# A change to a kernel

A Trainium2 kernel in raw Bass. Each change is traced through the code before it is run; then its result is given, and at the end why.

## The inputs

From the reference program:

~~~python
D_MODEL = 1024
BATCH = 1
SEQ = 256
DEPTH = 1
EPS = 1e-6
NEG = -1e30
A_HEADS = 8
A_KV_HEADS = 2
A_HEAD_DIM = 64
WINDOW = 128
BLOCK = 128
N_BUCKETS = 32
MAX_DISTANCE = 128
B_HEADS = 8
Q_LORA = 384
KV_LORA = 256
NOPE_DIM = 64
ROPE_DIM = 32
V_DIM = 64
ROPE_THETA = 10000.0
A_WIDTH = A_HEADS * A_HEAD_DIM
B_WIDTH = B_HEADS * V_DIM
MIX_WIDTH = A_WIDTH + B_WIDTH
IN_SPLITS = (A_WIDTH, A_KV_HEADS * A_HEAD_DIM, A_KV_HEADS * A_HEAD_DIM, Q_LORA, KV_LORA, ROPE_DIM)
IN_WIDTH = sum(IN_SPLITS)
N_EXPERTS = 16
EXPERT_FF = 1024
CAPACITY_FACTOR = 2
DEPTH_2 = 2
N_MIXERS = 2
S5_GROUP = 16
S5_GROUPS = D_MODEL // S5_GROUP
S5_STATE = 64
S5_CHUNK = 128
DT_MIN = 1e-3
DT_MAX = 1e-1
FOX_HEADS = 16
FOX_HEAD_DIM = D_MODEL // FOX_HEADS
Q_BLOCK = 128
FGATE_B_LO = 2.0
FGATE_B_HI = 6.0
D_FF = 2816
CONV_W = 3
N_S5 = (DEPTH_2 + 1) // 2
N_FOX = DEPTH_2 // 2
_drawn_inputs = setup_inputs
def setup_inputs(seed=0):
    out = dict(first_inputs(seed))
    for name, value in second_inputs(seed + 1).items():
        if name != "x":
            out[name + "_2"] = value
    return out
def setup_inputs(seed=0):
    import zlib
    import numpy as np
    out = dict(_drawn_inputs(seed))
    spreads = {}
    factors = {'a_sink': 8.0,
     'norm_g_2': 8.0,
     'ada_b_2': 5.599,
     's5_lam_re_2': 64.0,
     's5_lam_im_2': 64.0,
     's5_log_dt_2': 64.0,
     's5_b_re_2': 64.0,
     's5_b_im_2': 64.0,
     's5_c_re_2': 64.0,
     's5_c_im_2': 64.0,
     'ffn_conv_b_2': 8.0,
     'final_g_2': 32.78}
    for name, (base, spread) in spreads.items():
        noise = np.random.default_rng([zlib.crc32(name.encode()), seed]).standard_normal(out[name].shape)
        drawn = base * np.exp(spread * noise) if base else spread * noise
        out[name] = __import__('jax').numpy.asarray(drawn.astype(out[name].dtype))
    for name, factor in factors.items():
        out[name] = (out[name] * factor).astype(out[name].dtype)
    return out
~~~

## The kernel

This version passes the check below. Parts that the changes do not touch are left out, as marked.

~~~python
from contextlib import ExitStack
import concourse.bass as bass
import numpy as np
from concourse import mybir
F32 = mybir.dt.float32
I32 = mybir.dt.int32
F32R = mybir.dt.float32r
ALU = mybir.AluOpType
ACT = mybir.ActivationFunctionType
AX = mybir.AxisListType
ds = bass.ds
P = 128
D = 1024
T = 256
NT = T // P
NC = D // P
# ... lines 17 to 29 left out
BQ = NOPE + ROPE
# ... lines 31 to 34 left out
Z_COLS = [(0, 512), (512, 512), (1024, Z_W - 1024)]
# ... lines 36 to 45 left out
LAYERS = 4
# ... lines 47 to 82 left out
    half = BUCKETS // 2
# ... lines 84 to 98 left out
def weight_plan():
    order, slot_of, nth, before, high_slot = [], {}, {}, {}, {}
    uses, holds, at = [0] * SLOTS, [None] * SLOTS, 0
    def load(name, n=1, times=1, to=None, first=None, high=None):
        nonlocal at
        at = at if to is None else to
        first = sum(k[0] == name for k in order) if first is None else first
# ... lines 106 to 139 left out
    load("s5", 1, to=1, high=3)
    load("ada", 2, to=4)
    load("s5", 1, to=2, high=0)
    load("ada", 2, to=4)
    load("s5", 1, to=1, high=3)
    for _ in range(3):
        load("ada", 2, to=4)
    load("s5", 1, to=4, high=5)
    load("s5", 1, to=2, high=0)
# ... lines 149 to 151 left out
    load("fox", 1, to=2, high=0)
    load("ada", 1, to=1)
    load("ada", 1, to=3)
    for i in range(1, 8):
        raw, high = ((2, 0), (4, 5), (1, 3))[i % 3]
        load("fox", 1, to=raw, high=high)
# ... lines 158 to 160 left out
def released(name, i):
# ... lines 162 to 173 left out
    if name == "fox":
        return ("fox_mm", (2, 4, 6, 8, 11, 12)[i]) if i < 6 else ("foxout_mm", i - 3)
    k = int(name[-1])
# ... lines 177 to 183 stand in the diff
    order, slot_of, nth_of, before, high_slot = weight_plan()
    line_dram = nc.dram_tensor("bias_line", [AH, BANK], F32).ap()
    sums_dram = nc.dram_tensor("forget_sums", [FH, T], F32).ap()
    with ExitStack() as ctx:
# ... lines 188 to 190 left out
        def S(name):
            if name not in sems:
                sems[name] = ctx.enter_context(nc.semaphore(name))
            return sems[name]
        ps = ctx.enter_context(nc.psum_tensor("ps", [P, 8, BANK], F32))
# ... lines 196 to 199 left out
        with nc.sbuf_tensor("XH", [P, 2 * NT * D], F32) as XH:
# ... lines 201 to 203 left out
        XNr = XHr[:, 0:NT * D].rearrange("p (c t) -> p c t", c=NC)
        HT = XH[:, NT * D:2 * NT * D].rearrange("p (c t) -> p c t", c=NC)
# ... lines 206 to 213 left out
        mod = sb("mod", [P, LAYERS, 24])
        gsc = sb("gsc", [P, LAYERS, NC])
# ... lines 216 to 350 left out
        HTh, HTl = (split_part(i * NC * T, NC * T, "p (c t) -> p c t", c=NC) for i in range(2))
        at = 2 * NC * T
        uh, ul = (split_part(at + i * 4096, 4096, "p (b a n) -> p b a n", b=2, a=2) for i in range(2))
# ... lines 354 to 364 left out
        s5l, yl, y2h, y2l = low_at(S5_LOW), low_at(5 * D), low_at(14848), low_at(16896)
# ... lines 366 to 394 left out
        def apart_high(act, n, halves=(0, 1)):
            name = APART[n]
            act.wait_ge(filled_sem[slot_of[name]], filled_at(*name))
            for half in halves:
                a = slice(half * SLOT // 2, (half + 1) * SLOT // 2)
                act.activation(ringr[:, high_slot[name], a], ring[:, slot_of[name], a], ACT.Copy
                               ).then_inc(S("w_high"), 1)
        def apart_low(eng, n, half):
            name = APART[n]
            a = slice(half * SLOT // 2, (half + 1) * SLOT // 2)
            eng.wait_ge(S("w_high"), 2 * n + half + 1)
            eng.tensor_tensor(ringr[:, slot_of[name], a], ring[:, slot_of[name], a],
                              ringr[:, high_slot[name], a].bitcast(F32), ALU.subtract
                              ).then_inc(S(f"w_low{half}"), 1)
# ... lines 409 to 422 left out
        class Chain:
            def __init__(self, eng, name):
                self.eng, self.sem, self.n, self.i, self.per, self.m = eng, S(name), 0, None, 0, 0
            def __call__(self, ins):
                ins.then_inc(self.sem, 1)
                if self.i is None:
                    self.n += 1
                    self.eng.wait_ge(self.sem, self.n)
                else:
                    self.m += 1
                    self.eng.wait_ge(self.sem, self.i * self.per + (self.n + self.m))
            def mark(self, ins):
                ins.then_inc(self.sem, 1)
# ... lines 436 to 440 left out
            def wait(self, value):
                self.eng.wait_ge(self.sem, value)
# ... lines 443 to 450 left out
        def _(sp):
            for t in range(NT):
                sp.dma_start(X[:, t, :], x[0, t * P:(t + 1) * P, :]).then_inc(S(f"x{t}_loaded"), 16)
            def begin(name, i):
                for past in before[name, i]:
                    if past:
                        sem, value = released(*past)
                        sp.wait_ge(S(sem), value)
# ... lines 459 to 540 left out
        def _(pe):
            def filled(name, i, more=0):
                s = slot_of[name, i]
                pe.wait_ge(filled_sem[s], filled_at(name, i, more))
                return ring[:, s, :]
            def mm(o, l, r, a, z_, **kw):
                return pe.matmul(o, l, r, start=a, stop=z_, skip_group_check=True, **kw)
            def turn(k, t):
                for c in range(NC):
                    if c % 4 == 0:
                        pe.wait_ge(S("xn_normed" if c else "xn_first"), 2 * (k - 1) + t + 1)
                    last = pe.transpose(ps[:, TURN_BANKS[k][t][c // 4], (c % 4) * P:(c % 4) * P + P],
                                        normed_rows[k][:, t, c * P:c * P + P], ident)
                    if c % 4 == 3:
                        last.then_inc(S("xn_turned"), 1)
            def ht_ready(k):
                pe.wait_ge(S("ht_act"), k + 3)
# ... lines 558 to 563 stand in the diff
            def ada_product(n, bank=7):
                m, k = n % STEPS, SESSION_OF[n]
                _, m0, m1 = SESSIONS[k]
                w = filled("ada", n).rearrange("p (c n) -> p c n", c=NC)
                if n == 0:
                    pe.wait_ge(S("silu_c"), 1)
                elif m == m0:
                    pe.wait_ge(S("ada_copied"), k)
                    pe.wait_ge(S("ada_kept"), k)
                for c in range(NC):
                    j = c % 4
                    last = mm(ps[32 * j:32 * j + 32, bank, :], silz[:, c, STEPS - 1 - m:STEPS + 31 - m], w[:, c, :],
                              m == m0 and c < 4, m == m1 - 1 and c >= 4, tile_position=(0, 32 * j))
                last.then_inc(S("ada_mm"), 1)
            def ada_turn(k, at=0):
                pe.wait_ge(S("ada_copied"), k + 1)
                for q in range(4):
# ... lines 581 to 586 stand in the diff
                return [ringr[:, s, :].rearrange("p (c n) -> p c n", c=NC) for s in (high_slot[name, i],
                                                                                     slot_of[name, i])]
            def rows_by_parts(name, i, lh, ll, banks, sem, turned=None):
                wh, wl = parts(name, i)
                for t in range(NT):
                    for c in range(NC):
                        if turned is not None and t == 0 and c == NC // 2:
                            second_ready(turned)
                        for j, (l, w) in enumerate(((lh, wh), (ll, wh), (lh, wl))):
                            last = mm(ps[:, banks[t], :], l[:, c, t * P:t * P + P], w[:, c, :], c + j == 0,
                                      c == NC - 1 and j == 2)
                    last.then_inc(S(sem), 1)
            def features(name, i, rh, rl, banks, sem, turned=None, halves=(0, 1)):
                wh, wl = (ringr[:, s, :].rearrange("p (c n) -> p c n", c=NC) for s in (high_slot[name, i],
                                                                                      slot_of[name, i]))
                for half in halves:
                    pe.wait_ge(S(f"w_low{half}"), APART.index((name, i)) + 1)
# ... lines 604 to 613 stand in the diff
                for c in range(NC):
                    last = mm(ps[:, banks[c // 4], (c % 4) * P:(c % 4) * P + P],
                              mod[:, layer, 16 + c:17 + c].to_broadcast([P, P]), ident, True, True)
# ... lines 617 to 619 left out
            for _ in range(4):
                mm(ps[:, 7, 0:NC * (STEPS + 31)], zeros[:, 0:P], zeros, True, True)
# ... lines 622 to 624 left out
            for c in range(NC):
# ... lines 626 to 628 left out
                if c % 2:
                    last.then_inc(S("xn_turned"), 1)
            for _ in range(2):
                mm(ps[:, 7, 0:P], ident, ident, True, True)
            wz = ring[:, slot_of["w_in", 0], :].rearrange("p (c n) -> p c n", c=NC)
            pe.wait_ge(S("w_in_half"), 16)
            pe.wait_ge(S("ht_act"), 1)
            for t in range(NT):
                for c in range(NC):
# ... lines 638 to 640 left out
                    last = mm(ps[:, 4 + t, :], HT[:, c, t * P:t * P + P], wz[:, c, :], c == 0, c == 7)
                last.then_inc(S("z_mm"), 1)
                if t == 0:
                    pe.wait_ge(S("line_loaded"), 32)
                    mm(ps[0:AH, 6, 0:LINE], rb[:, :], K("onehot", BUCKETS + 1), True, True
                       ).then_inc(S("line_mm"), 1)
            for n in (1, 2):
                w = Z_COLS[n][1]
                wh, wl = (ringr[:, s, 0:NC * w].rearrange("p (c n) -> p c n", c=NC)
# ... lines 650 to 856 left out
            def rows_turn(t):
                for c in range(NC):
# ... lines 859 to 863 left out
                    if c % 2:
                        last.then_inc(S("xn_turned"), 1)
# ... lines 866 to 874 left out
            pe.wait_ge(S("ht_act"), 2)
# ... lines 876 to 916 left out
            def expert(i, b):
# ... lines 918 to 964 left out
                if tabled:
                    pe.wait_ge(S("sct_copied"), at(1, 1))
                    pe.wait_ge(S("table_ready"), i + 1)
                    for k in range(2):
                        for n in range(SL):
                            o = (k * SL + n) * S5P
                            last = mm(ps[:, 7, o:o + S5P], Bx[:, k, n, :], K("sel64"), True, True)
                    for q in range(4):
                        for k in range(2):
                            last = mm(ps[32 * q:32 * q + 32, 0, 0:SL * S5C], Bx[:, k, 0, 32 * q:32 * q + 32],
# ... lines 975 to 980 left out
                if early and b == 1:
                    pe.wait_ge(S("routed"), 5)
                    for c in range(NC):
                        if c >= 2:
                            pe.wait_ge(S("xe_copied"), 8 + c - 1)
                        gather(c, 5 + c % 2, "high", 2, NE)
                        gather(c, 5 + c % 2, "low", 2, NE)
# ... lines 988 to 996 left out
                for t in range(NT):
                    for n in range(2):
                        mm(ps[:, 2 * n + t, :], ScT[:, t * P:t * P + P], Ys[:, BANK * n:BANK * n + BANK],
# ... lines 1000 to 1002 left out
            for b in range(2):
                expert(0, b)
# ... lines 1005 to 1016 stand in the diff
            def bu(ct):
                pe.wait_ge(S("u_copied5"), 4)
# ... lines 1019 to 1021 left out
                for k in range(2):
                    for n in range(SL):
                        for q in range(4):
                            r = slice(32 * q, 32 * q + 32)
                            last = mm(ps[:, q, k * TJ:k * TJ + TJ], Bst[r, ct % 2, k, n, :],
                                      uP[r, ct, SL - 1 - n, :], n == 0, n == SL - 1, tile_position=(32 * q, 0))
                last.then_inc(S("bu_mm"), 1)
            def near(ct):
# ... lines 1030 to 1032 left out
                for n in range(SL):
                    w = (SL - n) * TJ
                    mm(ps[:, 4 + ct % 2, n * TJ:T], Kx[:, ct % 2, n, :], uT[:, ct, 0:w], n == 0, False)
            def far(ct):
                pe.wait_ge(S("st_ready"), 2 * ct + 2)
                pe.wait_ge(S("rot_out"), ct + 1)
                for n in range(SL):
                    for k in range(2):
                        for q in range(4):
                            last = mm(ps[32 * q:32 * q + 32, 4 + ct % 2, n * TJ:n * TJ + TJ],
# ... lines 1043 to 1045 left out
            def glu(i, half):
                features("s5", 2 + i, XNr, yl, (2 * i, 2 * i + 1), "glu_mm", halves=(half,))
# ... lines 1048 to 1051 left out
            ada_product(12)
            for ct in range(NC):
# ... lines 1054 to 1058 left out
                if ct + 1 < NC:
                    near(ct + 1)
                    ada_product(13 + ct)
# ... lines 1062 to 1073 left out
            for t in range(NT):
                for n in range(2):
                    b = 4 + 2 * n + t
                    wh, wl = (ringr[:, s, :].rearrange("p (c n) -> p c n", c=NC)
# ... lines 1078 to 1082 left out
                    for c in range(NC):
# ... lines 1084 to 1088 left out
                        for j, (l, w) in enumerate(((y2h, wh), (y2l, wh), (y2h, wl))):
                            last = mm(ps[:, b, :], l[:, c, a], w[:, c, :], c + j == 0, c == NC - 1 and j == 2)
                    last.then_inc(S("s5out_mm"), 1)
            def ffn(k, turned):
                def opened(b):
# ... lines 1094 to 1100 stand in the diff
                    opened(b)
                if k:
                    turn(turned, 1)
# ... lines 1104 to 1115 stand in the diff
                    pe.wait_ge(S("g_ready"), i * 2 + (NF * k + b + 1))
                    for i4 in range(4):
                        n, t = (i4 % 2, i4 // 2) if closing else (i4 // 2, i4 % 2)
                        for g, w in ((gh, dh), (gl, dh), (gh, dl)):
                            last = mm(ps[:, 4 + 2 * n + t, :], g[:, b, t * P:t * P + P],
# ... lines 1121 to 1126 left out
                def closed(b):
                    mm(ps[:, b, :], zb[0:1, 0:P], zb[0:1, :], False, True).then_inc(S("ffn_mm"), 1)
                first_ready(turned)
# ... lines 1130 to 1141 left out
            ada_product(20, 4)
            ada_product(21, 4)
            turn(3, 0)
            turn(3, 1)
            ada_product(22, 4)
            ada_product(23, 4)
            first_ready(3)
            features("fox", 0, XNr, foxl, (0, 1), "fox_mm", turned=3)
            ada_turn(5)
            for c in range(NC):
                last = mm(ps[0:FH, 4, 0:T], wf[:, c, :], HT[:, c, :], c == 0, c == NC - 1)
# ... lines 1153 to 1158 left out
            def values(n, t, bank, c0, c1):
                wh, wl = (ringr[:, s, :].rearrange("p (c n) -> p c n", c=NC)
# ... lines 1161 to 1169 left out
            def fox_out(t, n, bank, c0=0, c1=NC):
                wh, wl = (ringr[:, s, :].rearrange("p (c n) -> p c n", c=NC)
# ... lines 1172 to 1209 left out
        def _(act):
# ... lines 1211 to 1213 left out
            def warmed():
                own(act.activation(warm[:, :], ident[:, 0:1], ACT.Sqrt))
            def root(k, before, value, scratch):
                warmed()
# ... lines 1218 to 1221 left out
            def row_squares(k, t, n, sem, value):
                act.wait_ge(S(sem), value)
                a = slice(0, D) if n is None else slice(BANK * n, BANK * n + BANK)
                i = t + (n or 0)
                act.activation(normed_rows[k][:, t, a], X[:, t, a], ACT.Square, scale=float(D) ** -0.5,
                               accum_out=ss[:, i:i + 1]).then_inc(S("squares"), 1)
            def row_root(k, t0, t1):
                act.wait_ge(S("var_ready"), ROOTED[k] + (1 if t0 == 0 else 2))
                act.activation(std[:, t0:t1], ss[:, t0:t1], ACT.Sqrt).then_inc(S("std_ready"), 1)
            def row_normed(k, r, t, value):
# ... lines 1232 to 1257 stand in the diff
            def ada_keep(k, at=0):
                layer, m0, m1 = SESSIONS[k]
                act.wait_ge(S("ada_turned"), k + 1)
                act.activation(modraw[:, layer, 4 * m0:4 * m1].rearrange("p (m k) -> p k m", k=4),
                               ps[:, 7, at:at + 4 * STEPS].rearrange("p (k m) -> p k m", k=4)[:, :, m0:m1], ACT.Copy
                               ).then_inc(S("ada_kept"), 1)
            def exponentials(s):
                u, t, half, n = half_unit(s)
                act.wait_ge(S("max_ready"), s + 1)
                scale = float(BQ) ** -0.5 if 2 <= u < 4 else 1.0
                if s >= 2:
                    act.wait_ge(S("pt_turned"), 2 * s - 2)
                for h in range(4 * (s % 2), 4 * (s % 2) + 4):
                    src = score_a(h) if 2 <= u < 4 else Pex[:, h, 0:n]
                    act.activation(Pex[:, h, 0:n], src, ACT.Exp, bias=ngm[:, u, h:h + 1], scale=scale,
# ... lines 1273 to 1284 left out
            def o_scaled(k, c, a):
                act.wait_ge(S("sq_ready"), k + 1)
                for i in range(c, c + 4):
                    last = act.activation(oT[:, i, a], oT[:, i, a], ACT.Copy, scale=C("outg", i))
                    if k == 2 or i == c + 3:
                        last.then_inc(S("o_scaled"), 1)
            def win_high(n, half):
                raw, high, m = slot_of["w_in", n], high_slot["w_in", n], NC // 2 * Z_COLS[n][1]
                a = slice(half * m, half * m + m)
                act.wait_ge(filled_sem[raw], filled_at("w_in", n))
                act.activation(ringr[:, high, a], ring[:, raw, a], ACT.Copy).then_inc(S("row_w_high"), 1)
            act.wait_ge(S("cols_loaded"), 16)
            for c in range(4):
                act.wait_ge(S("xn_turned"), c // 2 + 1)
                last = act.activation(HT[:, c, :], ps[:, c // 2, (c % 2) * T:(c % 2) * T + T], ACT.Copy,
                                      scale=C("ln1", c))
            last.then_inc(S("ht_act"), 1)
            act.wait_ge(S("ht_act"), 1)
            act.activation(XNr[:, 0:4, :], HT[:, 0:4, :], ACT.Copy).then_inc(S("row_high"), 1)
            act.wait_ge(S("ht_dve"), 1)
            act.activation(XNr[:, 4:8, :], HT[:, 4:8, :], ACT.Copy).then_inc(S("row_high"), 1)
# ... lines 1306 to 1330 left out
            def qa_copied(t):
                act.wait_ge(S("qa_turned"), t + 1)
                act.activation(qTa[:, :, t * P:t * P + P], ps[:, t, :].rearrange("p (i t) -> p i t", i=4), ACT.Copy,
                               scale=aqs[:, 0:1]).then_inc(S("qa_copied"), 1)
# ... lines 1335 to 1354 left out
            act.activation(kTa[:, :], ps[:, 4, 0:T], ACT.Copy, scale=C("ak")).then_inc(S("qa_copied"), 1)
            own(act.activation(warm[:, :], ident[:, 0:1], ACT.Exp))
            for j in range(5):
                act.wait_ge(S("c_turned"), j // 2 + 1)
                act.activation(cT[:, j, :], ps[:, (5, 2, 3)[j // 2], (j % 2) * T:(j % 2) * T + T], ACT.Copy,
                               scale=C("cq", j) if j < 3 else C("ckv", j - 3)).then_inc(S("c_copied"), 1)
# ... lines 1361 to 1371 left out
            def qb_copied(g):
                act.wait_ge(S("qkb_turned"), g + 1)
                t, h = g // 2, 4 * (g % 2)
                act.activation(qTb[0:BQ, h:h + 4, t * P:t * P + P],
                               ps[0:BQ, 2 + g % 2, :].rearrange("p (h t) -> p h t", h=4), ACT.Copy,
                               scale=C("qbg")[0:BQ]).then_inc(S("qb_copied"), 1)
# ... lines 1378 to 1409 left out
            def rows_features(t):
                for c in range(4):
                    act.wait_ge(S("xn_turned"), 4 * t + 4 + c // 2 + 1)
                    last = act.activation(HT[:, c, t * P:t * P + P],
                                          ps[:, (4, 5)[c // 2], (c % 2) * T + t * P:(c % 2) * T + t * P + P], ACT.Copy,
                                          scale=C("ln2", c))
                last.then_inc(S("ht_act"), 1)
# ... lines 1417 to 1433 left out
            for t in range(NT):
                last = act.activation(lg[:, t, :], ps[:, 6, t * NE:t * NE + NE], ACT.Exp, bias=rmx[:, 1, t:t + 1],
                                      scale=rs[:, t:t + 1], accum_out=rmx[:, 2, t:t + 1])
# ... lines 1437 to 1446 left out
            def expert(i, b):
# ... lines 1448 to 1460 left out
                if isinstance(i, int) and b == 1:
                    for c in range(NC):
                        act.wait_ge(S("xe_mm"), 8 + c + 1)
                        act.activation(xeA[:, c, 2 * CAP:], ps[:, 5 + c % 2, 0:(NE - 2) * CAP], ACT.Copy,
                                       scale=C("ln2", c)).then_inc(S("xe_copied"), 1)
# ... lines 1466 to 1485 left out
            def bst(ct):
                if ct >= 2:
                    act.wait_ge(S("bu_mm"), ct - 1)
                for g in range(2):
# ... lines 1490 to 1503 stand in the diff
                bst(ct)
                cst(ct)
            for j in range(4):
# ... lines 1507 to 1511 left out
                if j == 1:
                    apart_high(act, 2, (0,))
            ada_copy(2)
            apart_high(act, 2, (1,))
            ada_keep(2)
            for ct in range(NC):
# ... lines 1518 to 1522 left out
                act.activation(HT[:, ct, :].rearrange("p (j i) -> p i j", i=SL),
# ... lines 1524 to 1529 left out
                if ct == 4:
                    act.wait_ge(S("y_copied"), 4)
                    act.activation(XNr[:, 0:4, :], HT[:, 0:4, :], ACT.Copy).then_inc(S("y_high"), 1)
                if ct in (4, 5):
                    apart_high(act, 3, (ct - 4,))
            act.wait_ge(S("y_copied"), NC)
            act.activation(XNr[:, 4:8, :], HT[:, 4:8, :], ACT.Copy).then_inc(S("y_high"), 1)
            apart_high(act, 4)
# ... lines 1538 to 1544 left out
            apart_high(act, 5)
            def ffn(k, turned, layer, roots, beside):
                def up_high(i, b, first=False):
                    ffn_filled(act, "up", k, b, i)
                    if not first:
                        act.wait_ge(S("up_mm"), i * 2 + (NF * k + b - 1))
                    act.activation(uh[:, b], ffn_raw("up", k, b).rearrange("p (a n) -> p a n", a=2), ACT.Copy
                                   ).then_inc(S("up_high"), 1)
                def down_high(i, b, first=False):
                    ffn_filled(act, "down", k, b, i)
                    if not first:
                        act.wait_ge(S("down_mm"), i * 2 + (NF * k + b - 1))
                    act.activation(dh[:, b, :], ffn_raw("down", k, b), ACT.Copy
                                   ).then_inc(S("down_high"), 1)
                warmed()
                up_high(0, 0, True)
# ... lines 1561 to 1574 stand in the diff
                act.activation(GB.rearrange("p (b n) -> p b n", b=2), ps[:, 2:4, :], ACT.Copy
                               ).then_inc(S("gate_copied"), 1)
                def tiles(i, ups, first=False):
                    for b in range(2):
# ... lines 1579 to 1584 left out
                        if b == 0:
                            down_high(i, 1, first)
                            if not ups:
                                beside()
# ... lines 1589 to 1594 left out
            ffn(0, 2, 1, 3, lambda: apart_high(act, 6, (0,)))
            warmed()
            apart_high(act, 6, (1,))
# ... lines 1598 to 1600 left out
            both_halves(3, 4, 2, XNr)
            ada_copy(5, 4)
            apart_high(act, 7)
            ada_keep(5)
            for j in range(4):
                act.wait_ge(S("fox_mm"), j + 1)
                act.activation(fqT[:, 2 * j:2 * j + 2, :], ps[:, j, :].rearrange("p (c t) -> p c t", c=2),
                               ACT.Copy, scale=float(FD) ** -0.5).then_inc(S("fq_copied"), 1)
                if j == 1:
                    apart_high(act, 8)
                    act.wait_ge(S("F_parts"), 1)
                    own(act.activation(ft[0:FH, 2, :], ft[0:FH, 1, :], ACT.Exp, scale=-1.0))
                    act.activation(ft[0:FH, 2, :], ft[0:FH, 2, :], ACT.Ln, bias=1.0).then_inc(S("f_log"), 1)
# ... lines 1614 to 1787 left out
        def _(v):
            own = Chain(v, "dve_own")
            tt, ts, stt = v.tensor_tensor, v.tensor_scalar, v.scalar_tensor_tensor
            def norm(k, scratch):
# ... lines 1792 to 1795 left out
                ts(ss[:, 0:NT], ss[:, 0:NT], 1.0 / D, EPS, ALU.mult, ALU.add).then_inc(S("var_ready"), 1)
# ... lines 1797 to 1799 left out
            def row_var(r, t):
                v.wait_ge(S("squares"), 3 * (r - 2) + (3 + 2 * t))
                if t:
                    return ts(ss[:, 1:2], ss[:, 1:2], ss[:, 2:3], EPS, ALU.add, ALU.add)
                return ts(ss[:, 0:1], ss[:, 0:1], EPS, None, ALU.add)
# ... lines 1805 to 1808 left out
            def row_normed(k, t):
                ts(normed_rows[k][:, t, BANK:D], X[:, t, BANK:D], rs[:, t:t + 1], None, ALU.mult
                   ).then_inc(S("xn_normed"), 1)
            def one_half(k, r, t):
# ... lines 1813 to 1824 stand in the diff
                v.wait_ge(S("ht_act"), 2 * k + t + 2)
                tt(low[:, 0:4, r], HT[:, 0:4, r], high[:, 0:4, r].bitcast(F32), ALU.subtract
                   ).then_inc(S("ht_low0"), 1)
            def second_low(k, t, high, low):
                r = slice(t * P, t * P + P)
# ... lines 1830 to 1844 stand in the diff
                return col.unsqueeze(2).to_broadcast(shape)
            v.wait_ge(S("cols_loaded"), 16)
            for c in range(4, 8):
                v.wait_ge(S("xn_turned"), c // 2 + 1)
                last = ts(HT[:, c, :], ps[:, c // 2, (c % 2) * T:(c % 2) * T + T], C("ln1", c), None, ALU.mult)
# ... lines 1850 to 1852 left out
            v.wait_ge(S("ht_act"), 1)
            v.wait_ge(S("ht_dve"), 1)
            for j in range(2):
                v.wait_ge(S("row_high"), j + 1)
                tt(xl[:, 4 * j:4 * j + 4, :], HT[:, 4 * j:4 * j + 4, :], XNr[:, 4 * j:4 * j + 4, :].bitcast(F32),
                   ALU.subtract).then_inc(S("row_low"), 1)
            def win_low(n, half):
                raw, high, m = slot_of["w_in", n], high_slot["w_in", n], NC // 2 * Z_COLS[n][1]
                a = slice(half * m, half * m + m)
                v.wait_ge(S("row_w_high"), 2 * n - 1 + half)
                tt(ringr[:, raw, a], ring[:, raw, a], ringr[:, high, a].bitcast(F32), ALU.subtract
# ... lines 1864 to 1866 left out
            ts(aqs[:, :], C("aq"), float(AD) ** -0.5, None, ALU.mult).then_inc(S("aqs_ready"), 1)
# ... lines 1868 to 1883 left out
            ts(ss13[:, :, 0:10], ss13[:, :, 0:10], 1.0 / AD, EPS, ALU.mult, ALU.add).then_inc(S("z_var"), 1)
# ... lines 1885 to 1899 left out
            ts(ss13[:, :, 10:13], ss13[:, :, 10:13], EPS, None, ALU.add).then_inc(S("z_var"), 1)
# ... lines 1901 to 1918 left out
            def maxima(s):
# ... lines 1920 to 1922 left out
                if not 2 <= u < 4:
                    if s >= 2:
                        v.wait_ge(S("pt_turned"), 2 * s - 2)
                    for h in range(h0, h0 + 4):
                        if u < 2:
                            bias = Lb[:, h, P * t:P * t + T][:, ::-1]
                        else:
                            bias = nf[:, 8 * half + h, 0:T] if t else nf[:, 8 * half + h, T:T + P]
# ... lines 1931 to 2013 left out
            for s in range(4):
# ... lines 2015 to 2021 left out
                if s == 1:
                    own(tt(ss24[:, :, 0:16], ss24[:, :, 0:16],
                           K("inv24")[:, 0:16].unsqueeze(1).to_broadcast([P, NT, 16]), ALU.mult))
                    ts(ss24[:, :, 0:16], ss24[:, :, 0:16], EPS, None, ALU.add).then_inc(S("qkv_var"), 1)
# ... lines 2026 to 2039 left out
            def o_var(m, b, n, a=slice(0, NT)):
                v.wait_ge(S("line_mm"), n + 2)
                ts(rso[:, m, a], ps[:, b, a], 1.0 / BANK, EPS, ALU.mult, ALU.add).then_inc(S("qkv_var"), 1)
# ... lines 2043 to 2045 left out
            def wo_added(g, sem):
# ... lines 2047 to 2049 left out
                stt(xs, ps[:, 2 + n if g < 6 else n, :], rso[:, g // 4, t:t + 1], xs, ALU.mult, ALU.add
                    ).then_inc(S(sem), 1)
# ... lines 2052 to 2088 left out
            def turned_angles():
# ... lines 2090 to 2101 left out
                ts(tk[:, 4, :], tk[:, 4, :], -1.0, PI / 2, ALU.mult, ALU.add).then_inc(S("s5_mul"), 1)
# ... lines 2103 to 2121 left out
            def rows_features(t):
                for c in range(4, 8):
                    v.wait_ge(S("xn_turned"), 4 * t + 4 + c // 2 + 1)
# ... lines 2125 to 2139 left out
            ts(ss[:, 0:NT], ss[:, 0:NT], 1.0 / D, EPS, ALU.mult, ALU.add).then_inc(S("var_ready"), 1)
# ... lines 2141 to 2210 left out
            def expert(i, b):
                def at(per, add):
                    return i * (2 * per) + (b * per + add)
                for t in range(NT):
                    e = slice(b, b + 1) if isinstance(i, int) else ds(i * 2 + b, 1)
                    last = ts(Gw[:, t, :], K("slot"), posT[:, t, e], aff[:, t, e], ALU.is_equal, ALU.mult)
# ... lines 2217 to 2231 left out
                for j, k in enumerate((0, 2, 1, 3)):
# ... lines 2233 to 2240 left out
            def add_gated(k, gb, sem, value, b, t, n):
                v.wait_ge(S(sem), value)
                a = slice(BANK * n, BANK * n + BANK)
# ... lines 2244 to 2252 stand in the diff
            def turns(ct):
                return (E[:, ct, s:s + 1, :, :].to_broadcast([P, 2, 4, TJ]) for s in range(2))
            def rotate_in(ct):
# ... lines 2256 to 2265 left out
            def y_low(j):
                v.wait_ge(S("y_high"), j + 1)
                a = slice(4 * j, 4 * j + 4)
                tt(yl[:, a, :], HT[:, a, :], XNr[:, a, :].bitcast(F32), ALU.subtract).then_inc(S("y_low"), 1)
            rotate_in(0)
            ready = driven(0)
            for ct in range(NC):
# ... lines 2273 to 2281 left out
                for s, turn in enumerate(turns(ct)):
# ... lines 2283 to 2294 left out
            apart_low(v, 3, 0)
            apart_low(v, 2, 1)
            y_low(1)
            apart_low(v, 3, 1)
            modulation(4, 1, 3)
            apart_low(v, 4, 0)
            apart_low(v, 4, 1)
            for j in range(4):
                v.wait_ge(S("glu_sig"), j + 1)
                a = slice(2 * j, 2 * j + 2)
                own(tt(uT[:, a, :], uT[:, a, :], HT[:, a, :], ALU.mult))
# ... lines 2306 to 2308 left out
            for half in range(2):
                apart_low(v, 5, half)
            v.wait_ge(S("gate_copied"), 1)
            def ffn(k, turned, layer, roots, added, beside):
                def up_low(i, b):
                    v.wait_ge(S("up_high"), i * 2 + (NF * k + b + 1))
                    tt(ul[:, b, :, :], ffn_raw("up", k, b).rearrange("p (a n) -> p a n", a=2),
                       uh[:, b, :, :].bitcast(F32), ALU.subtract).then_inc(S("up_low"), 1)
# ... lines 2317 to 2319 left out
                       ALU.subtract).then_inc(S("down_low"), 1)
                added(0, 0)
                added(0, 1)
# ... lines 2323 to 2334 stand in the diff
                up_low(0, 1)
                down_low(0, 0)
                cw, cb = COLS["convw"][0], COLS["convb"][0]
                def tiles(i, ups):
                    for b in range(2):
# ... lines 2340 to 2342 left out
                        own(ts(cv[:, b, :], apd[:, b, 0:T], w(0), pc[:, ds(i * 2 + (cb + k * NF + b), 1)],
# ... lines 2344 to 2354 left out
                        if b == 0:
                            down_low(i, 1)
                            if not ups:
                                beside()
# ... lines 2359 to 2365 left out
                v.wait_ge(S("gate_copied"), layer + 1)
# ... lines 2367 to 2370 left out
            ffn(0, 2, 1, 3, s5_added, lambda: apart_low(v, 6, 0))
# ... lines 2372 to 2384 left out
            ts(f1, f0, -1.0, None, ALU.mult).then_inc(S("F_parts"), 1)
# ... lines 2386 to 2498 left out
~~~

## The check

Each version is built for the chip and then run in the instruction-level simulator with its race detector on. The run must end, and the outputs must be finite and agree with the reference within bounds. A version can fail by a data race, a semaphore race, a deadlock, NaN or inf, wrong values, a read of memory that it has not written, or a refusal by the build. The simulator fills memory that was never written with NaN and refuses most reads of bytes that still belong to an earlier tile. The race detector takes semaphore waits and drains, with what follows from them, as order. Queue order serves between TensorE's matmuls and transposes, except in the row-tile case below; on another engine it does not order a compute instruction's write after an earlier compute instruction's read, whatever the distance. It also counts as data races, when nothing orders them, two engines on one PSUM bank and 32-partition quadrant, reads included; two matmuls from different row tiles of one tiling mode into one bank and quadrant; and two Pool instructions in which different Q7 cores both read or both write the same 16 partitions, the cores being counted from each operand's start partition. A wait on an engine's compute instruction covers its earlier compute instructions. Most reads of SBUF or PSUM bytes last written under another tensor's name are refused, padding included.

## Change 1, to the kernel above

~~~diff
--- before.py
+++ after.py
@@ -177,7 +177,7 @@
     return name[:-1] + "_low", NF * (k + 1)
 SESSIONS = [(0, 0, 6), (1, 0, 2), (1, 2, 6), (2, 0, 6), (3, 0, 2), (3, 2, 6)]
 SESSION_OF = [k for k, (_, a, b) in enumerate(SESSIONS) for _ in range(a, b)]
-TURN_BANKS = {1: ((0, 2), (1, 3)), 2: ((2, 3), (0, 1)), 3: ((2, 3), (0, 1)), 4: ((4, 5), (0, 1))}
+TURN_BANKS = {1: ((0, 2), (1, 3)), 2: ((2, 3), (0, 1)), 3: ((2, 3), (0, 5)), 4: ((4, 5), (0, 1))}
 ROOTED = {2: 2, 3: 3, 4: 5, 5: 6, 6: 8}
 def build(nc, x, cons, cols, rows, relb, wrt, wff, bf16z, w_in, w_qb, w_kvb, w_o, w_gate, w_up, w_down, ada_w,
           s5_in, s5_glu, s5_out, braw, craw, fox_in, fox_out, up0, dn0, up1, dn1, final_g, out):
@@ -558,6 +558,7 @@
                 pe.wait_ge(S("ht_dve"), k + 3)
             def first_ready(k):
                 pe.wait_ge(S("ht_act"), 2 * k + 3)
+            def low_ready(k):
                 pe.wait_ge(S("ht_low0"), 2 * k)
             def second_ready(k):
                 pe.wait_ge(S("ht_dve"), 2 * k + 3)
@@ -581,6 +582,8 @@
                     last = mm(ps[:, 7, at + STEPS * q:at + STEPS * q + STEPS], adaS[:, k % 2, q * P:q * P + P],
                               K("sel4")[:, 0:STEPS], True, True)
                 last.then_inc(S("ada_turned"), 1)
+            def highs_first(c0):
+                return [(c, j) for js in ((0, 1), (2,)) for c in range(c0, c0 + 4) for j in js]
             def parts(name, i):
                 for half in range(2):
                     pe.wait_ge(S(f"w_low{half}"), APART.index((name, i)) + 1)
@@ -604,10 +607,12 @@
                     if half and turned is not None:
                         second_ready(turned)
                     for f in range(4):
-                        for c in range(4 * half, 4 * half + 4):
-                            for j, (w, h) in enumerate(((wh, rh), (wl, rh), (wh, rl))):
-                                last = mm(ps[:, banks[f // 2], (f % 2) * T:(f % 2) * T + T],
-                                          w[:, c, f * P:f * P + P], h[:, c, :], c + j + f % 2 == 0, c == NC - 1 and j == 2)
+                        for c, j in highs_first(4 * half):
+                            if turned is not None and half + f + c == 0 and j == 2:
+                                low_ready(turned)
+                            w, h = ((wh, rh), (wl, rh), (wh, rl))[j]
+                            last = mm(ps[:, banks[f // 2], (f % 2) * T:(f % 2) * T + T],
+                                      w[:, c, f * P:f * P + P], h[:, c, :], c + j + f % 2 == 0, c == NC - 1 and j == 2)
                         if half and f % 2:
                             last.then_inc(S(sem), 1)
             def gate_rows(layer, banks):
@@ -1005,12 +1010,12 @@
             with pe.Fori(1, NE // 2) as i:
                 for b in range(2):
                     expert(i, b)
-            ada_product(8)
             turn(1, 0)
             turn(1, 1)
-            ada_product(9)
+            ada_product(8)
             first_ready(1)
             features("s5", 0, XNr, s5l, (4, 5), "u_mm", turned=1)
+            ada_product(9)
             ada_product(10)
             features("s5", 1, XNr, s5l, (6, 3), "u_mm")
             ada_product(11)
@@ -1094,7 +1099,7 @@
                     mm(ps[:, b, :], zb[0:1, 0:P], zb[0:1, :], True, False)
                 if k:
                     pe.wait_ge(S("ht_act"), 2 * turned + 2)
-                    pe.wait_ge(S("ht_wide"), 2 * turned - 1)
+                    pe.wait_ge(S("ht_high"), 2 * turned - 1)
                 for b in (4, 6, 5, 7):
                     if b == 5 and not k:
                         turn(turned, 1)
@@ -1104,12 +1109,14 @@
                 def up(i, b, first=False):
                     pe.wait_ge(S("up_low"), i * 2 + (NF * k + b + 1))
                     for a in range(2):
-                        for c in range(NC):
-                            if first and a == 0 and c == NC // 2:
+                        for c, j in highs_first(0) + highs_first(NC // 2):
+                            if first and a + c == 0 and j == 2:
+                                low_ready(turned)
+                            if first and a == 0 and c == NC // 2 and j == 0:
                                 second_ready(turned)
-                            for j, (w, h) in enumerate(((uh, HTh), (ul, HTh), (uh, HTl))):
-                                last = mm(ps[:, b, a * T:a * T + T], w[:, b, a, c * P:c * P + P], h[:, c, :],
-                                          c + j == 0, c == NC - 1 and j == 2)
+                            w, h = ((uh, HTh), (ul, HTh), (uh, HTl))[j]
+                            last = mm(ps[:, b, a * T:a * T + T], w[:, b, a, c * P:c * P + P], h[:, c, :],
+                                      c + j == 0, c == NC - 1 and j == 2)
                     last.then_inc(S("up_mm"), 1)
                 def down(i, b, closing=False):
                     pe.wait_ge(S("down_low"), i * 2 + (NF * k + b + 1))
@@ -1232,26 +1239,38 @@
                 act.wait_ge(S("rs_ready"), ROOTED[r] + value)
                 act.activation(normed_rows[k][:, t, 0:BANK], X[:, t, 0:BANK], ACT.Copy, scale=rs[:, t:t + 1]
                                ).then_inc(S("xn_first"), 1)
-            def features_in(k, t, layer, high):
+            def evicted(k, t, layer, half):
                 r = slice(t * P, t * P + P)
-                act.wait_ge(S("xn_turned"), 4 * k + 8 + 2 * t + 1)
-                for c in range(4):
-                    last = act.activation(HT[:, c, r], ps[:, TURN_BANKS[k][t][0], c * P:c * P + P], ACT.Identity,
-                                          bias=mod[:, layer, c:c + 1], scale=gsc[:, layer, c:c + 1])
+                act.wait_ge(S("xn_turned"), 4 * k + 8 + 2 * t + 1 + half)
+                for c in range(2):
+                    last = act.activation(HT[:, 4 * half + c, r], ps[:, TURN_BANKS[k][t][half], c * P:c * P + P],
+                                          ACT.Identity, bias=mod[:, layer, 4 * half + c:4 * half + c + 1],
+                                          scale=gsc[:, layer, 4 * half + c:4 * half + c + 1])
                 own(last)
-                act.activation(high[:, 0:4, r], HT[:, 0:4, r], ACT.Copy).then_inc(S("ht_act"), 1)
-            def features_high(k, t, high):
+            def high_part(k, t, half, high, wide, sem):
                 r = slice(t * P, t * P + P)
-                act.wait_ge(S("ht_wide"), 2 * (k - 1) + t + 1)
-                act.activation(high[:, 4:8, r], HT[:, 4:8, r], ACT.Copy).then_inc(S("ht_high"), 1)
-            def both_halves(k, r, layer, high):
+                act.wait_ge(S("ht_wide"), 4 * (k - 1) + wide)
+                act.activation(high[:, 4 * half:4 * half + 4, r], HT[:, 4 * half:4 * half + 4, r], ACT.Copy
+                               ).then_inc(S(sem), 1)
+            def row_half(k, t, layer, high):
+                evicted(k, t, layer, 0)
+                high_part(k, t, 0, high, 2 * t + 1, "ht_act")
+            def row_half_end(k, t, layer, high):
+                evicted(k, t, layer, 1)
+                high_part(k, t, 1, high, 2 * t + 2, "ht_high")
+            def both_halves(k, r, layer, high, beside=None):
                 row_root(r, 0, NT)
                 for t in range(NT):
                     row_normed(k, r, t, 1)
                 for t in range(NT):
-                    features_in(k, t, layer, high)
+                    evicted(k, t, layer, 0)
+                    high_part(k, t, 0, high, t + 1, "ht_act")
+                if beside:
+                    beside()
                 for t in range(NT):
-                    features_high(k, t, high)
+                    evicted(k, t, layer, 1)
+                for t in range(NT):
+                    high_part(k, t, 1, high, t + 3, "ht_high")
             def ada_copy(k, bank=7):
                 act.wait_ge(S("ada_mm"), SESSION_OF.index(k) + SESSION_OF.count(k))
                 act.activation(adaS[:, k % 2, :], ps[:, bank, :], ACT.Copy).then_inc(S("ada_copied"), 1)
@@ -1490,14 +1509,13 @@
                     last = act.activation(Bst[:, ct % 2, :, :, 64 * g:64 * g + 64].rearrange("p k n s -> p (k n) s"),
                                           Bt[:, ct, :, :], ACT.Copy, scale=K("mask2")[:, g:g + 1])
                 last.then_inc(S("st_ready"), 1)
+            warmed()
             apart_high(act, 0, (0,))
-            warmed()
             row_squares(1, 0, None, "x_added", 4 * NE + 2)
             for n in range(2):
                 row_squares(1, 1, n, "x_added", 4 * NE + 3 + n)
             act.wait_ge(S("mod_ready"), 1)
-            both_halves(1, 2, 0, XNr)
-            apart_high(act, 0, (1,))
+            both_halves(1, 2, 0, XNr, lambda: apart_high(act, 0, (1,)))
             apart_high(act, 1)
             act.wait_ge(S("cst_zero"), 1)
             for ct in range(2):
@@ -1561,14 +1579,14 @@
                 row_squares(turned, 0, None, "x_gated", 8 * k + 2)
                 row_root(roots, 0, 1)
                 row_normed(turned, roots, 0, 1)
-                features_in(turned, 0, layer, HTh)
+                row_half(turned, 0, layer, HTh)
                 row_squares(turned, 1, 0, "x_gated", 8 * k + 3)
-                features_high(turned, 0, HTh)
+                row_half_end(turned, 0, layer, HTh)
                 row_squares(turned, 1, 1, "x_gated", 8 * k + 4)
                 row_root(roots, 1, 2)
                 row_normed(turned, roots, 1, 2)
-                features_in(turned, 1, layer, HTh)
-                features_high(turned, 1, HTh)
+                row_half(turned, 1, layer, HTh)
+                row_half_end(turned, 1, layer, HTh)
                 up_high(0, 1, True)
                 down_high(0, 0, True)
                 act.wait_ge(S("gate_mm"), layer + 1)
@@ -1813,12 +1831,13 @@
                 row_var(r, t).then_inc(S("var_ready"), 1)
                 row_inverse(r, t, t + 1, t + 1)
                 row_normed(k, t)
-            def features_in(k, t, layer):
+            def evicted(k, t, layer, half):
                 r = slice(t * P, t * P + P)
-                v.wait_ge(S("xn_turned"), 4 * k + 8 + 2 * t + 2)
-                for c in range(4, 8):
-                    last = ts(HT[:, c, r], ps[:, TURN_BANKS[k][t][1], (c - 4) * P:(c - 4) * P + P],
-                              gsc[:, layer, c:c + 1], mod[:, layer, c:c + 1], ALU.mult, ALU.add)
+                v.wait_ge(S("xn_turned"), 4 * k + 8 + 2 * t + 1 + half)
+                for c in range(2, 4):
+                    last = ts(HT[:, 4 * half + c, r], ps[:, TURN_BANKS[k][t][half], c * P:c * P + P],
+                              gsc[:, layer, 4 * half + c:4 * half + c + 1], mod[:, layer, 4 * half + c:4 * half + c + 1],
+                              ALU.mult, ALU.add)
                 last.then_inc(S("ht_wide"), 1)
             def first_low(k, t, high, low):
                 r = slice(t * P, t * P + P)
@@ -1830,15 +1849,20 @@
                 v.wait_ge(S("ht_high"), 2 * (k - 1) + t + 1)
                 tt(low[:, 4:8, r], HT[:, 4:8, r], high[:, 4:8, r].bitcast(F32), ALU.subtract
                    ).then_inc(S("ht_dve"), 1)
-            def both_halves(k, r, layer, high, low):
+            def both_halves(k, r, layer, high, low, beside=None):
                 row_var(r, 0)
                 row_var(r, 1).then_inc(S("var_ready"), 1)
                 row_inverse(r, 0, NT, 1)
                 for t in range(NT):
                     row_normed(k, t)
                 for t in range(NT):
-                    features_in(k, t, layer)
+                    evicted(k, t, layer, 0)
+                for t in range(NT):
                     first_low(k, t, high, low)
+                for t in range(NT):
+                    evicted(k, t, layer, 1)
+                if beside:
+                    beside()
                 for t in range(NT):
                     second_low(k, t, high, low)
             def bcast(col, shape):
@@ -2244,9 +2268,10 @@
                 own(tt(normed_rows[k][:, t, a], ps[:, b, :], gb[:, a], ALU.mult))
                 tt(X[:, t, a], X[:, t, a], normed_rows[k][:, t, a], ALU.add).then_inc(S("x_gated"), 1)
             v.wait_ge(S("x_added"), 4 * NE + 4)
-            both_halves(1, 2, 0, XNr, s5l)
-            v.wait_ge(S("w_low0"), 1)
-            apart_low(v, 0, 1)
+            def first_block():
+                v.wait_ge(S("w_low0"), 1)
+                apart_low(v, 0, 1)
+            both_halves(1, 2, 0, XNr, s5l, first_block)
             apart_low(v, 1, 0)
             apart_low(v, 1, 1)
             apart_low(v, 2, 0)
@@ -2323,12 +2348,14 @@
                 up_low(0, 0)
                 one_half(turned, roots, 0)
                 added(1, 0)
-                features_in(turned, 0, layer)
+                evicted(turned, 0, layer, 0)
+                evicted(turned, 0, layer, 1)
                 first_low(turned, 0, HTh, HTl)
                 added(1, 1)
                 second_low(turned, 0, HTh, HTl)
                 one_half(turned, roots, 1)
-                features_in(turned, 1, layer)
+                evicted(turned, 1, layer, 0)
+                evicted(turned, 1, layer, 1)
                 first_low(turned, 1, HTh, HTl)
                 second_low(turned, 1, HTh, HTl)
                 own(v.memset(apd[:, :, 0:2], 0.0))
~~~

### Trace

1. The hunks in order.
 - `TURN_BANKS[3]`: row tile 1 moves from banks (0,1) to (0,5).
 - `first_ready` loses its `ht_low0` wait, which becomes `low_ready`.
 - `highs_first` is new: four chunks with j 0 and 1, then the same four with j 2.
 - `features` (PE) uses that order, with `low_ready` before the first j 2.
 - `ada_product(8)` goes after `turn(1, 1)`, and `ada_product(9)` after the first `features`.
 - `ffn` (PE), k=1: the wait on `ht_wide` becomes `ht_high`, 2*turned-1.
 - `up` (PE): same reordering.
 - ACT: `features_in` becomes `evicted(k,t,layer,half)` plus `high_part`, on `xn_turned`, `ht_wide`, `ht_act` and `ht_high`.
 - ACT: `warmed()` and `apart_high(act, 0, (1,))` move, and the ffn body uses `row_half` and `row_half_end`.
 - DVE: `evicted` takes chunks 2 and 3 of each half; `both_halves` gains `beside`; `first_block` and the ffn body are reordered.

2. `TURN_BANKS[3]`. `features("fox", 0, XNr, foxl, (0, 1), ...)` writes banks 0 and 1 in its first half. Could that overwrite a transpose not yet read? Bank 0 holds chunks 0-3 of tile 1. `first_ready(3)` waits for `ht_act` 9, which comes from `high_part` after `ht_wide` 10, so both engines have read bank 0. Chunks 4-7 of tile 1 now lie in bank 5, which this product does not touch. Bank 5 was an ffn output bank (`4 + 2 * n + t`, n=0, t=1). Row tile 1 is normalised only after that bank is added into X, and `turn` waits for `xn_normed`/`xn_first`. This closes on those waits as far as the printed lines show.

3. `features` order. For half 0, f=0 the sequence is (0,0),(0,1),(1,0)...(3,1),(0,2)..(3,2). Start is true only where `c + j + f % 2 == 0`, that is (0,0) on even f, which is the first matmul issued in the bank. Odd f has no start and finds cleared bits in its own columns, so it overwrites. This is the idiom the Trainium skill's PSUM page gives for two groups in one bank. Half 1 has c≥4, so it never starts. `low_ready(turned)` fires at f=0, c=0, j=2 before `rl` is first read; later f values follow it in queue order. Stop is at (7,2), the last of its list. The arithmetic holds.

4. `up` order. At a=0 the list starts at (0,0) with start. At a=1 (0,0) starts again and clears the bank's bits, but the a=0 group is complete, so its data stays. `low_ready` precedes (0,2), and `second_ready` precedes (4,0). Chunks 4-7 are not read before it. Closed.

5. `ada_product(8)`. `SESSION_OF` has six 0s, two 1s, then 2s, so n=8 has m=2=m0 and waits for `ada_copied` 2 and `ada_kept` 2. Those come from sessions 0 and 1, n=0..7, already issued. The printed plan loads `s5` to slot 1, then two `ada` from slot 4, then `s5` to slot 2, and the first s5 block does not wait for either ada product. No cycle appears in these lines; `released` is partly left out.

6. Semaphore totals. `xn_turned` before k=1 is 4+8=12. ACT and DVE wait for `4 * k + 8 + 2 * t + 1 + half`: 13 and 14 for t=0, 15 and 16 for t=1. `turn` increments once per four chunks, so these match. `ht_wide` now rises 4 per k. In `both_halves` the DVE order is half 0 t0, half 0 t1, half 1 t0, half 1 t1, giving 1,2,3,4, and ACT waits for t+1 and t+3. In ffn the order is t0 both halves and t1 both halves, and ACT waits for 2t+1 and 2t+2. For turned=2 that is 5..8, for turned=4 it is 13..16. All agree.

7. k=1 of ffn (turned 4): `ht_act` 10 is 3+6+1 and `ht_high` 7 is 6+1, both tile 0. `ht_high` 7 follows `ht_wide` 14, so banks 4 and 5 are read by both engines before the opening matmuls. Closed.

8. SBUF dependences. ACT `high_part` reads chunks 0,1 of its half after `own(last)` and chunks 2,3 after `ht_wide`. DVE `first_low` reads after `ht_act`, and `second_low` after `ht_high`. Those waits cover the data.

9. PSUM reads in `evicted`: do the two engines share a bank? ACT runs `for c in range(2)` over `ps[:, TURN_BANKS[k][t][half], c * P:c * P + P]`. DVE runs `for c in range(2, 4)` over the same expression. For k=1, t=0, half=0 the bank is 0 on both: ACT columns 0-255, DVE columns 256-511, all 128 partitions. ACT's wait is `xn_turned` ≥ 13, and DVE's wait is `xn_turned` ≥ 13. Both are released by one PE increment.

10. Does anything else order those two reads? DVE's next increment, `ht_wide` 1, is waited for by ACT only in `high_part`, after ACT's own bank reads. DVE waits for `ht_act` 4 only in `first_low`, after its bank reads. Before them, ACT has issued its `row_normed` parts and DVE its own; `turn` needs both, so both engines are ahead of the increment and neither is behind the other's eviction. The pair is unordered.

11. Old code for comparison: ACT read bank `TURN_BANKS[k][t][0]` and DVE bank `TURN_BANKS[k][t][1]`, which are always different. The Trainium skill's PSUM page says that ScalarE reading together with VectorE reading one bank and quadrant raises the collision error, even at disjoint columns. Disjoint columns therefore do not close this.

12. Other instances: t=1 of k=1 in bank 1, half 1 in banks 2 and 3, and every half of k=2, 3 and 4 have the same shape.

13. Deadlock of the reordered streams. At k=1, DVE `first_block` needs `w_high` 2, which ACT raises in `beside` before its half 1 evictions. DVE half 1 evictions need only `xn_turned`. In ffn, ACT `row_squares` at 8k+3 needs `added(1, 0)`, issued before DVE's evictions, and 8k+4 needs `added(1, 1)`, after `first_low`, whose `ht_act` comes from `row_half` earlier. No cycle.

14. Weighing. The arithmetic, counts and SBUF order close. The ACT and DVE reads of one PSUM bank in `evicted` are unordered for every k, first in bank 0 at k=1, and the check counts reads of one bank and quadrant. The forecast is a data race by PSUM bank conflict.

Verdict before the run: it fails with a data race (chance of passing: 3 in 100).

### Result

The version failed with a data race.

~~~text
PsumBankConflict: PSUM bank conflict (core 0): Activation READ(ps) and the earlier DVE READ(ps) both use PSUM bank 0, partitions 0-31, and nothing orders them: the earlier instruction is DVE instruction #480 and engine Activation is only synchronized with DVE instructions through #476.
Prior Instruction I-6595 : DVE TensorScalarPtr out=[dt.float32@XH_set+2816:[[4096, 128], [1, 128]]] in=[dt.float32@ps_set+384:[[4096, 128], [1, 128]], dt.float32@gsc_set+3:[[32, 128], [1, 1]], dt.float32@mod_set+3:[[96, 128], [1, 1]]] op0=AluOpType.mult reverse0=False op1=AluOpType.add reverse1=False apply_transpose=False is_tensor_scalar_addr=False is_scalar_tensor_tensor=False is_tensor_tensor_scan=False negate_second_output=False  update:S[ht_wide]++1
Current Instruction I-4755 : ACT Activation wait:S[xn_turned]>=13 out=[dt.float32@XH_set+2048:[[4096, 128], [1, 128]]] in=[dt.float32@ps_set:[[4096, 128], [1, 128]], dt.float32@mod_set:[[96, 128], [1, 1]], dt.float32@gsc_set:[[32, 128], [1, 1]], 0] func=ActivationFunctionType.Identity 
~~~

## Trying a fix

Steps 9, 10 and 12 found it: Activation's read of `ps` bank 0 and DVE #480's read at ps+384 both follow `xn_turned` 13, and Activation is synchronized only through #476. The `ht_wide` wait must precede ACT's bank reads, for every k and half.

~~~diff
--- before.py
+++ after.py
@@ -1240,7 +1240,8 @@
                 act.activation(normed_rows[k][:, t, 0:BANK], X[:, t, 0:BANK], ACT.Copy, scale=rs[:, t:t + 1]
                                ).then_inc(S("xn_first"), 1)
-            def evicted(k, t, layer, half):
+            def evicted(k, t, layer, half, wide):
                 r = slice(t * P, t * P + P)
                 act.wait_ge(S("xn_turned"), 4 * k + 8 + 2 * t + 1 + half)
+                act.wait_ge(S("ht_wide"), 4 * (k - 1) + wide)
                 for c in range(2):
                     last = act.activation(HT[:, 4 * half + c, r], ps[:, TURN_BANKS[k][t][half], c * P:c * P + P],
@@ -1248,15 +1249,14 @@
                                           scale=gsc[:, layer, 4 * half + c:4 * half + c + 1])
                 own(last)
-            def high_part(k, t, half, high, wide, sem):
+            def high_part(k, t, half, high, sem):
                 r = slice(t * P, t * P + P)
-                act.wait_ge(S("ht_wide"), 4 * (k - 1) + wide)
                 act.activation(high[:, 4 * half:4 * half + 4, r], HT[:, 4 * half:4 * half + 4, r], ACT.Copy
                                ).then_inc(S(sem), 1)
             def row_half(k, t, layer, high):
-                evicted(k, t, layer, 0)
-                high_part(k, t, 0, high, 2 * t + 1, "ht_act")
+                evicted(k, t, layer, 0, 2 * t + 1)
+                high_part(k, t, 0, high, "ht_act")
             def row_half_end(k, t, layer, high):
-                evicted(k, t, layer, 1)
-                high_part(k, t, 1, high, 2 * t + 2, "ht_high")
+                evicted(k, t, layer, 1, 2 * t + 2)
+                high_part(k, t, 1, high, "ht_high")
             def both_halves(k, r, layer, high, beside=None):
                 row_root(r, 0, NT)
@@ -1264,12 +1264,12 @@
                     row_normed(k, r, t, 1)
                 for t in range(NT):
-                    evicted(k, t, layer, 0)
-                    high_part(k, t, 0, high, t + 1, "ht_act")
+                    evicted(k, t, layer, 0, t + 1)
+                    high_part(k, t, 0, high, "ht_act")
                 if beside:
                     beside()
                 for t in range(NT):
-                    evicted(k, t, layer, 1)
+                    evicted(k, t, layer, 1, t + 3)
                 for t in range(NT):
-                    high_part(k, t, 1, high, t + 3, "ht_high")
+                    high_part(k, t, 1, high, "ht_high")
             def ada_copy(k, bank=7):
                 act.wait_ge(S("ada_mm"), SESSION_OF.index(k) + SESSION_OF.count(k))
~~~

Each ACT read of a bank now follows DVE's read of it, and DVE goes on only to other banks. No count changes. DVE's evictions of a half never wait for ACT's eviction of that half, so no cycle appears. The moved wait still covers `high_part`. What remains is a second fault that this one hid, in the moved banks, the earlier `first_ready` or the left-out lines; that keeps the chance below certain. Chance of passing: 77 in 100.

The patched version passed the check.

The run confirms that ordering ACT's bank reads after DVE's clears the race, and shows no second fault; the patched version was not run on a chip. It cures the fault, giving up concurrent eviction by both engines within one tile's half. "must precede" is too strong: ordering DVE after ACT, or giving each engine its own bank, could also serve. No run tested the `both_halves` and `ffn` hunks apart.

## Why change 1 failed

The deciding rule is in the Trainium skill's PSUM page: two engines on one bank and quadrant collide, reads included, even at disjoint columns. Before the change ACT read bank `[0]` and DVE bank `[1]` of each pair.

A chip can be harmed: the page measured ScalarE-read with VectorE-read raising status 1004 and mostly wrong data, and here nothing orders the two reads.

The trace in hindsight. Steps 9 and 10 decided it. Recounted, `xn_turned` 12 before k=1, `ht_act` 9 and 10, `ht_wide` 10 and 14, `ht_high` 7 and `w_high` 2 all hold. One reason in step 10 is false: `turn` waits only for `xn_first`, which ACT raises, before the transposes of chunks 0-3 and their increment to 13, and waits for DVE's `xn_normed` only at chunk 4, so DVE's `row_normed` need not be ahead of that increment. The step's conclusion, that the pair is unordered, holds.

Step 2 (the last user of bank 5) and step 5 (`released`) rested partly on left-out lines. The patched version keeps the reordered products, the moved `ada_product` calls and bank 5 for tile 1's chunks 4-7 of k=3, and passes in the simulator, so those doubts settle for the check. The failing run named only bank 0; the further instances in step 12 follow from the same code, and the patch orders them too.

To carry over. When PSUM evacuation is re-split between ScalarE and VectorE, list for each engine the bank and quadrant of every read or write between its releasing wait and the next cross-engine wait; separate columns of one bank and quadrant do not separate the engines.
